# A change to a kernel

A Trainium2 kernel in Tile for eight cores. Each change is traced through the code before it is run; then its result is given, and at the end why.

## The inputs

From the reference program:

~~~python
D_MODEL = 1024
BATCH = 1
SEQ = 512
DEPTH = 1
HEAD_DIM = 64
N_SB = 4
N_MOBA = 4
N_FOX = 4
N_DSA = 4
BRANCH_W = 4 * HEAD_DIM
N_BRANCH = 4
Q_BLOCK = 128
MOBA_BLOCK = 256
MOBA_TOPK = 3
MOBA_Q_CHUNK = 32
DSA_TOPK = 256
IDX_HEADS = 8
IDX_DIM = 32
T5_BUCKETS = 32
T5_MAX_DIST = 128
D_FF = 2816
CONV_W = 3
RMS_EPS = 1e-6
NEG_BIG = -1e30
IN_SIZES = (
    [BRANCH_W] * 3
    + [BRANCH_W] * 3
    + [BRANCH_W] * 3 + [N_FOX]
    + [BRANCH_W, HEAD_DIM, HEAD_DIM]
    + [IDX_HEADS * IDX_DIM, IDX_DIM, IDX_HEADS]
)
P_IN = int(sum(IN_SIZES))
IN_SPLITS = tuple(int(v) for v in np.cumsum(IN_SIZES)[:-1])
kernel_name = "hybrid_gated_sb_moba_fox_dsa_trunk"
_drawn_inputs = setup_float32
def setup_float32(seed: int = 0) -> dict:
    key = jax.random.key(0)
    ks = jax.random.split(key, 14)
    nrm = jax.random.normal
    f32 = jnp.float32
    return {
        "x": nrm(ks[0], (BATCH, SEQ, D_MODEL), f32),
        "norm_mix_g": 1.0 + 0.02 * nrm(ks[1], (DEPTH, D_MODEL), f32),
        "norm_ffn_g": 1.0 + 0.02 * nrm(ks[2], (DEPTH, D_MODEL), f32),
        "norm_final_g": 1.0 + 0.02 * nrm(ks[3], (D_MODEL,), f32),
        "w_in": nrm(ks[4], (DEPTH, D_MODEL, P_IN), f32) * D_MODEL ** -0.5,
        "fox_b_f": 1.0 + 0.1 * nrm(ks[5], (DEPTH, N_FOX), f32),
        "t5_bias": 0.5 * nrm(ks[6], (T5_BUCKETS, N_MOBA + N_DSA), f32),
        "w_gate": nrm(ks[7], (DEPTH, N_BRANCH, D_MODEL, D_MODEL), f32) * D_MODEL ** -0.5,
        "w_branch": nrm(ks[8], (DEPTH, N_BRANCH, BRANCH_W, D_MODEL), f32) * BRANCH_W ** -0.5,
        "w_out": nrm(ks[9], (DEPTH, D_MODEL, D_MODEL), f32) * D_MODEL ** -0.5,
        "w_up": nrm(ks[10], (DEPTH, D_MODEL, 2 * D_FF), f32) * D_MODEL ** -0.5,
        "conv_w": nrm(ks[11], (DEPTH, CONV_W, 2 * D_FF), f32) * CONV_W ** -0.5,
        "conv_b": 0.01 * nrm(ks[12], (DEPTH, 2 * D_FF), f32),
        "w_down": nrm(ks[13], (DEPTH, D_FF, D_MODEL), f32) * D_FF ** -0.5,
    }
def setup_float32(seed=0):
    import zlib
    import numpy as np
    out = dict(_drawn_inputs(seed))
    spreads = {}
    factors = {'norm_mix_g': 3.132,
     'norm_ffn_g': 3.725,
     'norm_final_g': 2.994,
     'fox_b_f': 6.627,
     'conv_b': 7.883}
    for name, (base, spread) in spreads.items():
        noise = np.random.default_rng([zlib.crc32(name.encode()), seed]).standard_normal(out[name].shape)
        drawn = base * np.exp(spread * noise) if base else spread * noise
        out[name] = __import__('jax').numpy.asarray(drawn.astype(out[name].dtype))
    for name, factor in factors.items():
        out[name] = (out[name] * factor).astype(out[name].dtype)
    return out
def setup_inputs():
    return {k: jnp.asarray(v).astype(jnp.bfloat16) for k, v in setup_float32(0).items()}
~~~

## The kernel

This version passes the check below. Parts that the changes do not touch are left out, as marked.

~~~python
import math
import numpy as np
import ml_dtypes
import concourse.bass as bass
import concourse.tile as tile
from concourse import mybir
BF = mybir.dt.bfloat16
F32 = mybir.dt.float32
FR = mybir.dt.float32r
A = mybir.ActivationFunctionType
ALU = mybir.AluOpType
AX = mybir.AxisListType
G8 = [list(range(8))]
NEG = -1e30
D = 1024
S = 512
FF = 2816
FC = FF // 8
DELTA = 2.0 ** -100
# ... lines 20 to 25 stand in the diff
        "w_down": (None, eight, None),
    }
def _bucket(d):
    n = np.maximum(d, 0)
    nf = np.maximum(n, 1).astype(np.float32)
    large = 16 + (np.log(nf / np.float32(16)) / np.float32(math.log(8.0)) * np.float32(16)).astype(np.int32)
    large = np.minimum(large, 31)
    return np.where(n < 16, n, large)
def _consts():
    bf = ml_dtypes.bfloat16
    percore = np.zeros((8, 128, 576), np.float32)
    pp = np.arange(128)[:, None]
    for c in range(8):
        p = c % 2
        q64 = 2 * np.arange(64)[None, :] + p
        percore[c, :, 0:64] = np.where(pp >= q64, NEG, 0.0)
        key = np.arange(256)[None, :]
        percore[c, :, 64:320] = np.where(key > 2 * pp + p, NEG, 0.0)
        half = pp // 64
# ... lines 45 to 51 stand in the diff
    neg1 = -np.ones((128, 128))
    swap = np.where(j == (pp + 64) % 128, 1.0, 0.0)
# ... lines 54 to 59 stand in the diff
    for a in range(2):
        for q in range(128):
            sel[q, a, 2 * (q % 16) + a] = 1.0
    stk = np.zeros((128, 4, 2, 96))
    for r in range(4):
# ... lines 65 to 75 stand in the diff
            oh[c, b[ok], e * 1024 + ar[ok]] = 1.0
            oh[c, 32, e * 1024 + ar[~ok]] = NEG
    return percore.astype(bf), shared.astype(bf), oh.astype(bf)
def kernel(tc, ins, outs):
    nc = tc.nc
    out = outs[0]
    percore, shared, oh = _consts()
    percore_d = nc.inline_tensor(percore, name="percore_c")
    shared_d = nc.inline_tensor(shared, name="shared_c")
    oh_d = nc.inline_tensor(oh, name="onehot_c")
    pid = nc.sync.partition_id()
    hd = nc.sync.snap(pid // 2)
    par = nc.sync.snap(pid % 2)
    ppid = nc.gpsimd.partition_id()
    ppar = nc.gpsimd.snap(ppid % 2)
    tpid = nc.tensor.partition_id()
    tpar = nc.tensor.snap(tpid % 2)
    with tc.sbuf_pool(name="sb", bufs=1) as P, \
            tc.tile_pool(name="dr", bufs=1, space=bass.MemoryType.DRAM) as DR, \
            tc.psum_pool(name="ps", bufs=1) as PS:
        def mm(name):
            return PS.tile([128, 512], F32, name=name, tag="mm", bufs=3)
        def gtp(name):
            return PS.tile([128, 512], F32, name=name, tag="gt", bufs=1)
        def ixp(name):
            return PS.tile([128, 512], F32, name=name, tag="ix", bufs=3)
# ... lines 102 to 113 stand in the diff
        swapb = sh[:, 1152:1280]
        route = [sh[:, 1280:1408], sh[:, 1408:1536]]
        rsumb = sh[:, 1536:1664]
        eye2 = sh[:, 1664:1792]
# ... lines 118 to 125 stand in the diff
        ohs = P.tile([33, 2048], BF, name="ohs", tag="t_ohs", bufs=1)
        dma(out=ohs[:], in_=oh_d[bass.ds(pid, 1), :, :].rearrange("o p f -> (o p) f"))
        tab = P.tile([33, 8], BF, name="tab")
        nc.gpsimd.memset(tab[:], 1.0)
        dma(out=tab[0:32, 0:4], in_=ins["t5_bias"][:, 4:8])
        dma(out=tab[0:32, 4:5], in_=ins["t5_bias"][:, bass.ds(hd, 1)])
        wq = P.tile([128, 8, 641], BF, name="wq", tag="t_wq", bufs=1)
        wblk = lambda base, t, g: dma(out=wq[:, :, base + t * 64:base + (t + 1) * 64],
                                      in_=wiv[:, :, bass.ds(hd * 64 + (t * 768 + g * 256), 64)])
        for t in range(2):
            wblk(192, t, 1)
# ... lines 137 to 156 stand in the diff
        eps = P.tile([128, 1], F32, name="eps")
        nc.vector.memset(eps[:], 1e-6)
        c40 = P.tile([128, 1], F32, name="c40")
        nc.vector.memset(c40[:], 40.0)
        onec = P.tile([128, 1], BF, name="onec")
        nc.vector.memset(onec[:], 1.0)
# ... lines 163 to 167 left out
        gT = P.tile([128, 16], F32, name="gT")
        nc.vector.tensor_copy(gT[:, 0:8], gb[:, 0:8])
        wik = P.tile([128, 8, 3, 32], BF, name="wik", tag="t_wrep", bufs=1)
        for r in range(3):
            nc.gpsimd.tensor_copy(wik[:, :, r, :], wix[:, :, 256:288])
        eyef = P.tile([128, 128], F32, name="eyef")
        nc.gpsimd.tensor_copy(eyef[:], eye)
        wz = P.tile([128, S], BF, name="wz", tag="t_wz", bufs=1)
        nc.vector.memset(wz[:], 0.0)
        pwz = PS.tile([128, 512], F32, name="pwz", tag="tp", bufs=1)
        def warm(n):
# ... lines 179 to 240 stand in the diff
        for r in range(4):
            nc.tensor.matmul(pqs[0:96, r * 128:(r + 1) * 128], lhsT=stk[:, r, 0, :], rhs=qh[:], start=True, stop=False)
            nc.tensor.matmul(pqs[0:96, r * 128:(r + 1) * 128], lhsT=stk[:, r, 1, :], rhs=ql[:], start=False, stop=True)
        qst = P.tile([96, 8, 192], BF, name="qst")
        nc.gpsimd.memset(qst[:].rearrange("p g i -> p (g i)"), 0.0)
        nc.scalar.copy(qst[:, :, 64:128], pqs[0:96, :].rearrange("p (g i) -> p g i", g=8))
        R = P.tile([128, 4, 2, 256], F32, name="R", tag="t_R", bufs=1)
        iacc = [P.tile([128, 256], F32, name=f"iacc{g}") for g in range(2)]
        for r in range(4):
            pS = ixp(f"pS{r}")
# ... lines 251 to 257 stand in the diff
                wixr = P.tile([128, 8], F32, name="wixr")
                nc.scalar.copy(wixr[:], pw2[:, 0:8])
            nc.scalar.activation(R[:, r].rearrange("p e j -> p (e j)"), pS[:], A.Relu)
            for g in range(2):
                h = g * 4 + r
                if r == 0 and g == 1:
# ... lines 264 to 283 stand in the diff
            n, c0 = (1, 4) if e < 2 else (4, 0)
            nc.tensor.matmul(pu[0:n, :], lhsT=tab[:, c0:c0 + n], rhs=ohs[:, e * 512:(e + 1) * 512], start=True, stop=True)
            nc.scalar.copy(us[0:n, e // 2, (e % 2) * 512:(e % 2 + 1) * 512], pu[0:n, :])
        ud = DR.tile([5, 1024], BF, name="ud")
        dma(out=ud[0:4, :], in_=us[0:4, 1, :])
        dma(out=ud[4:5, :], in_=us[0:1, 0, :])
        udap = ud[:]
        def toep(offset, step, n):
            return bass.AP(udap.tensor, udap.offset + offset, [[step, n], [1, 512]])
        mbb = P.tile([128, S], BF, name="mbb", tag="t_mbb", bufs=1)
        dma(out=mbb[:], in_=toep(4 * 1024 + 1, 2, 128))
# ... lines 295 to 304 stand in the diff
        src = sc
        with tc.high_priority():
            for it in range(16):
                l8 = L[:, 1 + it * 8:9 + it * 8]
# ... lines 309 to 311 left out
                    src = wk
        swapf = P.tile([128, 128], F32, name="swapf")
        nc.gpsimd.tensor_copy(swapf[:], swapb)
# ... lines 315 to 322 stand in the diff
        csf = cst[:].rearrange("r m c -> r (m c)")
        for hf in range(2):
            dma(out=csf[hf * 4:hf * 4 + 3, 0:FC], in_=ins["conv_w"][0, :, bass.ds(pid * FC + hf * FF, FC)])
            dma(out=csf[hf * 4 + 3:hf * 4 + 4, 0:FC], in_=ins["conv_b"][:, bass.ds(pid * FC + hf * FF, FC)])
        gf = P.tile([128, 256], BF, name="gf")
        for q in range(4):
# ... lines 329 to 351 stand in the diff
        for j in range(4):
            nc.tensor.matmul(z(co[j], co[j] + wdt[j]), lhsT=kA[0:64, j * 128:(j + 1) * 128], rhs=qA[0:64, 64 * j:256], start=(j in (0, 2)), stop=False, skip_group_check=True)
            nc.tensor.matmul(z(co[j], co[j] + 64), lhsT=eye, rhs=sbm, start=False, stop=True, skip_group_check=True)
        e1 = P.tile([128, 640], F32, name="e1", tag="t_e1", bufs=1)
        sp = P.tile([128, 640], FR, name="sp", tag="t_sp", bufs=1)
        trif = P.tile([128, 2, 128], FR, name="trif")
        nc.gpsimd.tensor_copy(trif[:].rearrange("p a j -> p (a j)"), sh[:, 896:1152])
        w = P.tile([128, 640], BF, name="w", tag="t_w", bufs=1)
        for lo, hi in ((0, 512), (512, 640)):
            nc.scalar.activation(e1[:, lo:hi], z(lo, hi), A.Relu, bias=c40[:], scale=-1.0)
# ... lines 362 to 403 stand in the diff
            for j2 in range(j + 1, 4):
                o = 64 * (j2 - j)
                nc.tensor.matmul(z(co[j] + o, co[j] + wdt[j]), lhsT=trif[:, 1, :], rhs=sp[:, co[j2]:co[j2] + wdt[j2]], start=False, stop=(j2 == 3), skip_group_check=True)
        for lo, hi in ((0, 512), (512, 640)):
            nc.scalar.activation(w[:, lo:hi], z(lo, hi), A.Exp)
# ... lines 409 to 439 stand in the diff
            for k in range(8):
                nc.tensor.matmul(p_[:], lhsT=wg[:, b, k, :], rhs=xh[:, k, :], start=(k == 0), stop=(k == 7))
            gn = P.tile([128, S], F32, name=f"gn{b}", tag=("t_e1", "t_sp")[b % 2], bufs=1)
            nc.scalar.copy(gn[:], p_[:])
            nc.gpsimd.tensor_tensor(gn[:], gn[:], rb[:], op=ALU.mult)
# ... lines 445 to 460 stand in the diff
                nc.scalar.activation(pe[:, 0:n], pe[:, 0:n], A.Copy, scale=rc[:])
            else:
                nc.vector.tensor_scalar(pe[:, 0:n], pe[:, 0:n], rc[:], None, op0=ALU.mult)
            return pe
        def fxmb(which):
            pTs = P.tile([128, 4, 256], BF, name=f"pT{which}")
            for t in range(2):
# ... lines 468 to 474 stand in the diff
                    nc.tensor.matmul(ps[:, 0:n], lhsT=flip, rhs=mbb[:, 512 - n:512], start=False, stop=True)
                pe = soft_rows(ps, n, f"{which}{t}", True)
                pT = tp([128, 4, 128], f"pt{which}{t}")
                nb = n // 128
                for j in range(nb):
                    nc.tensor.transpose(pT[:, j, :], pe[:, j * 128:(j + 1) * 128], eye)
                nc.scalar.copy(pTs[:, 0:nb, t * 128:(t + 1) * 128], pT[:, 0:nb, :])
# ... lines 482 to 490 left out
        for hf in range(2):
            dma(out=wu[:, :, hf, :], in_=wuv[:, :, bass.ds(pid * FC + hf * FF, FC)])
        wd = P.tile([128, 3, D], BF, name="wd", tag="t_wq", bufs=1)
        dma(out=wd[:, 0:2, :], in_=ins["w_down"][0, 0:256, :].rearrange("(m p) c -> p m c", p=128))
        dma(out=wd[0:96, 2, :], in_=ins["w_down"][0, 256:352, :])
        ev1 = P.tile([64, 8, 3, 256], BF, name="ev1", tag="t_wqr", bufs=1)
        with tc.collective(replica_groups=G8, shared_outs=[ev1[:]], sems=1, stream="a") as cc:
# ... lines 498 to 506 stand in the diff
            cand = P.tile([128, 129], F32, name="cand")
            nc.vector.tensor_tensor(cand[:], L[:], pL[:, 128::-1], op=ALU.min)
            thr = P.tile([128, 1], F32, name="thr")
            nc.vector.reduce_max(thr[:], cand[:], axis=AX.X)
            km = P.tile([128, 256], BF, name="km")
            nc.vector.tensor_scalar(km[:], sc[:], thr[:], NEG, op0=ALU.is_lt, op1=ALU.mult)
            pTd = P.tile([128, 4, 2, 128], BF, name="pTd")
            for pr in range(2):
                ps = ixp(f"sd{pr}")
# ... lines 516 to 520 left out
                pT = PS.tile([128, 4, 128], BF, name=f"ptd{pr}", tag="ix", bufs=3)
# ... lines 522 to 529 left out
            for e in range(2):
                for j in range(4):
                    nc.tensor.matmul(po[e * 64:(e + 1) * 64, 0:128], lhsT=V[:, j, 192:256], rhs=pTd[:, j, :, e * 64:(e + 1) * 64],
                                     start=(j == 0), stop=(j == 3), tile_position=(0, e * 64))
            nc.vector.tensor_copy(pl2[:].rearrange("p a i -> p (a i)"), po[:, 0:128])
            ev2 = P.tile([128, 8, 2, 64], BF, name="ev2", tag="t_ev2", bufs=1)
            with tc.collective(replica_groups=G8, shared_outs=[ev2[:]], sems=1, stream="b") as cc:
# ... lines 537 to 542 stand in the diff
        acc = P.tile([128, S], F32, name="acc")
        for b in range(3):
            y = mm(f"y{b}")
            for t in range(2):
                for h in range(4):
                    nc.tensor.matmul(y[:, t * 256:(t + 1) * 256], lhsT=wb[:, b, h, :], rhs=ev1[:, 2 * h + t, b, :], start=(h == 0), stop=(h == 3))
            tb = P.tile([128, S], F32, name=f"tb{b}", tag=("t_fr", "t_fr2", "t_fr3")[b])
            accv = acc[:].rearrange("c (i t) -> c t i", t=2)
            dst = accv if b == 0 else tb[:].rearrange("c (t i) -> c t i", t=2)
            nc.vector.scalar_tensor_tensor(dst, th[:, b], 1.0, y[:].rearrange("c (t i) -> c t i", t=2), op0=ALU.add, op1=ALU.mult)
            if b > 0:
                nc.gpsimd.tensor_tensor(accv, accv, dst, op=ALU.add)
        y = mm("y3")
        mxa = P.tile([128, 2, 8, 256], BF, name="mxa", tag="t_xh", bufs=1)
# ... lines 557 to 572 stand in the diff
                cc.wait_inc(r, inc, acquire=[mxa[:, th_]])
        mhalf = P.tile([128, 1], F32, name="mhalf")
        nc.gpsimd.memset(mhalf[:], -0.5)
# ... lines 576 to 593 stand in the diff
            nc.scalar.copy(sr[:], pss[0:1, 0:256])
            sra = P.tile([8, 256], FR, name=f"sra{th_}")
            with tc.collective(replica_groups=G8, shared_outs=[sra[:]], sems=1, stream=f"e{th_}") as cc:
                (r,) = cc.sems
                inc = cc.remote_dma_broadcast_einops(sra[:], sr[:], remote_sem=r, repeat="R p f -> S (R p) f")
                cc.wait_inc(r, inc, acquire=[sra[:]])
            rst = P.tile([128, 256], F32, name=f"rst{th_}")
            rsts.append((sra, rst))
        hs = P.tile([128, 3, 2, S + 2], BF, name="hs", tag="t_R", bufs=1)
        nc.gpsimd.memset(hs[:, :, :, 0:2], 0.0)
# ... lines 604 to 610 stand in the diff
        for t in range(2):
            nc.gpsimd.tensor_copy(x2o[:, t], x2a[:, t, :, bass.ds(ppid * 32, 32)])
        def rstd2(t):
            sra, rst = rsts[t]
            pb = ixp(f"pb{t}")
            nc.tensor.matmul(pb[:, 0:256], lhsT=ones[0:8, :], rhs=sra[:], start=True, stop=True)
            nc.scalar.activation(rst[:], pb[:, 0:256], A.Ln, bias=eps[:])
            nc.scalar.activation(rst[:], rst[:], A.Exp, scale=-0.5)
        def up(t, m):
            n = MW[m]
            p_ = mm(f"pu{t}{m}")
# ... lines 622 to 642 left out
        def down(t):
            for a in range(2):
                for hf in range(2):
                    p_ = mm(f"pd{t}{a}{hf}")
# ... lines 647 to 654 left out
            with tc.collective(replica_groups=G8, shared_outs=[dr[:, t]], sems=1, stream=f"f{t}") as cc:
                (r,) = cc.sems
                inc = cc.remote_dma_broadcast_einops(dr[:, t], dn[:, t], remote_sem=r, rearrange="R (S p) t f -> S (R p) t f")
                cc.wait_inc(r, inc, acquire=[dr[:, t]])
        def final(t):
            yf = mm(f"yf{t}")
            for q in range(4):
# ... lines 662 to 665 left out
                for a in range(2):
                    nc.tensor.matmul(o, lhsT=sel[:, a, :], rhs=dr[:, t, a, q * 256:(q + 1) * 256], start=False, stop=(a == 1),
                                     skip_group_check=True, tile_position=(0, q * 32))
# ... lines 669 to 678 left out
            with tc.collective(replica_groups=G8, shared_outs=[foa[:, t]], sems=1, stream=f"g{t}") as cc:
                (r,) = cc.sems
                inc = cc.remote_dma_broadcast_einops(foa[:, t], fo[:], remote_sem=r, repeat="R p f -> S p R f")
                cc.wait_inc(r, inc, acquire=[foa[:, t]])
# ... lines 683 to 699 left out
~~~

## The check

Each version is built for the chip and then run in the instruction-level simulator with its race detector on. The run must end, and the outputs must be finite and agree with the reference within bounds. A version can fail by a data race, a semaphore race, a deadlock, NaN or inf, wrong values, a read of memory that it has not written, or a refusal by the build. The simulator fills memory that was never written with NaN and refuses most reads of bytes that still belong to an earlier tile. Tile gives a tile its slot at its first write; tiles of one tag take their slots in the order in which the code first writes them, while other ready work may be reordered; a deadlock over slots is found when the kernel is built.

## Change 1, to the kernel above

~~~diff
--- before.py
+++ after.py
@@ -20,6 +20,7 @@
 def input_shard_spec():
     eight = ("core_a", "core_b", "hbm")
     return {
+        "x": (None, eight, None),
         "w_gate": (None, None, None, eight),
         "w_branch": (None, None, None, eight),
         "w_out": (None, None, eight),
@@ -45,7 +46,7 @@
         i = pp % 64
         kk = half * 256 + key
         tie = np.where(half == 0, -key * DELTA, -256.0 * (key + 1) * DELTA)
-        percore[c, :, 320:576] = np.where(kk > 8 * i + c, NEG, tie)
+        percore[c, :, 320:576] = np.where(kk > 64 * c + i, NEG, tie)
     eye = np.eye(128)
     j = np.arange(128)[None, :]
     tri = np.where(pp >= j, -1.0, 0.0)
@@ -54,6 +55,7 @@
     r0 = np.where((pp < 64) & (pp % 64 == j % 64), 1.0, 0.0)
     r1 = np.where((pp >= 64) & (pp % 64 == j % 64), 1.0, 0.0)
     rsum = np.where(pp % 32 == j % 32, 1.0, 0.0)
+    le = np.where(pp <= j, 1.0, 0.0)
     flip = np.where(j == 127 - pp, 1.0, 0.0)
     flip64 = np.where((j // 64 == pp // 64) & (j % 64 == 63 - pp % 64), 1.0, 0.0)
     sel = np.zeros((128, 2, 32))
@@ -65,11 +67,11 @@
         for e in range(32):
             stk[r * 32 + e, r, 0, e] = stk[r * 32 + e, r, 0, 64 + e] = stk[r * 32 + e, r, 1, 32 + e] = 1.0
     shared = np.concatenate([eye, stk.reshape(128, 768), tri, neg1, swap, r0, r1, rsum, 2 * eye, flip, flip64,
-                             sel.reshape(128, 64)], axis=1)
+                             sel.reshape(128, 64), le], axis=1)
     oh = np.zeros((8, 33, 2048), np.float32)
     ar = np.arange(1024)
     for c in range(8):
-        for e, shift in enumerate((c % 2, c)):
+        for e, shift in enumerate((c % 2, 64 * c - 448)):
             dist = 511 - ar + shift
             b = _bucket(dist)
             ok = dist >= 0
@@ -102,12 +104,11 @@
         def tp(shape, name):
             return PS.tile(shape, BF, name=name, tag="tp", bufs=1)
         dma = nc.sync.dma_start
-        xt = P.tile([128, 4, D], BF, name="xt", tag="t_xt", bufs=1)
-        sh = P.tile([128, 2112], BF, name="sh")
+        xo = P.tile([64, D], BF, name="xo", tag="t_wds", bufs=1)
+        dma(out=xo[:], in_=ins["x"][0])
+        sh = P.tile([128, 2240], BF, name="sh")
         eye = sh[:, 0:128]
         nc.scalar.dma_start(out=eye, in_=shared_d[:, 0:128])
-        for a in range(4):
-            dma(out=xt[:, a, :], in_=ins["x"][0, a * 128:(a + 1) * 128, :])
         gb = P.tile([128, 16], BF, name="gb")
         nc.scalar.dma_start(out=gb[:, 0:8], in_=ins["norm_mix_g"][0].rearrange("(k p) -> p k", k=8))
         stk = sh[:, 128:896].rearrange("p (r t m) -> p r t m", r=4, t=2)
@@ -118,8 +119,9 @@
         flip, flip64 = sh[:, 1792:1920], sh[:, 1920:2048]
         sel = sh[:, 2048:2112].rearrange("p (a r) -> p a r", a=2)
         wiv = ins["w_in"][0].rearrange("(k p) c -> p k c", k=8)
-        wix = P.tile([128, 8, 296], BF, name="wix")
-        dma(out=wix[:], in_=wiv[:, :, 2692:2988])
+        wix = P.tile([128, 8, 296], BF, name="wix", tag="t_wix", bufs=1)
+        dma(out=wix[:, 0:4], in_=wiv[:, 0:4, 2692:2988])
+        dma(out=wix[:, 4:8], in_=wiv[:, 4:8, 2692:2988])
         dma(out=sh[:, 128:896], in_=shared_d[:, 128:896])
         pc = P.tile([128, 576], BF, name="pc")
         sbm, fxm, ixm = pc[:, 0:64], pc[:, 64:320], pc[:, 320:576]
@@ -137,20 +139,20 @@
             wblk(0, t, 0)
             if t == 0:
                 dma(out=pc[:], in_=percore_d[bass.ds(pid, 1), :, :].rearrange("o p f -> (o p) f"))
-        dma(out=sh[:, 896:2112], in_=shared_d[:, 896:2112])
+        dma(out=sh[:, 896:2240], in_=shared_d[:, 896:2240])
         wblk(192, 2, 1)
         dma(out=wq[:, :, 384:385], in_=wiv[:, :, bass.ds(hd + 2304, 1)])
         wblk(0, 2, 0)
         for t in range(3):
             wblk(385, t, 2)
         dma(out=wq[:, :, 577:641], in_=wiv[:, :, 2628:2692])
-        fb = P.tile([65, 1], BF, name="fb")
-        dma(out=fb[64:65, :], in_=ins["fox_b_f"][:, bass.ds(hd, 1)])
+        fb = P.tile([128, 1], BF, name="fb")
+        dma(out=fb[:], in_=ins["fox_b_f"][0, bass.ds(hd, 1)].partition_broadcast(128))
         wds = P.tile([128, 8, 320], BF, name="wds", tag="t_wds", bufs=1)
         dma(out=wds[:], in_=wiv[:, :, 2308:2628])
-        wg = P.tile([128, 4, 8, 128], BF, name="wg", tag="t_xt", bufs=1)
+        wg = P.tile([128, 4, 8, 128], BF, name="wg", tag="t_wg", bufs=1)
         dma(out=wg[:].rearrange("p b k c -> p (b k) c"), in_=ins["w_gate"][0].rearrange("b (k p) c -> p (b k) c", k=8))
-        wb = P.tile([64, 3, 4, 128], BF, name="wb")
+        wb = P.tile([64, 3, 4, 128], BF, name="wb", tag="t_wix", bufs=1)
         dma(out=wb[:].rearrange("p b h c -> p (b h) c"), in_=ins["w_branch"][0, 0:3].rearrange("b (h p) c -> p (b h) c", h=4))
         wbd = P.tile([128, 2, 128], BF, name="wbd")
         dma(out=wbd[:], in_=ins["w_branch"][0, 3].rearrange("(h p) c -> p h c", h=2))
@@ -179,62 +181,70 @@
             for _ in range(n):
                 nc.tensor.matmul(pwz[:], lhsT=wz[:, 0:128], rhs=wz[:], start=True, stop=True)
         warm(6)
-        xh = P.tile([128, 8, S], BF, name="xh", tag="t_xh", bufs=1)
-        xl = P.tile([128, 8, S], BF, name="xl", tag="t_xl", bufs=1)
-        pts = [PS.tile([128, 2, S], BF, name=f"pt{i}", tag=("mm", "mm", "mm", "gt")[i], bufs=(3, 3, 3, 1)[i]) for i in range(4)]
-        for a in range(4):
-            for k in range(8):
-                nc.tensor.transpose(pts[k // 2][:, k % 2, a * 128:(a + 1) * 128], xt[:, a, k * 128:(k + 1) * 128], eye)
-        warm(4)
-        xr = P.tile([128, 8, S], FR, name="xr", tag="t_xr", bufs=1)
+        pto = PS.tile([128, 2, S], BF, name="pto", tag="mm", bufs=3)
+        ptv = pto[:, 0, :].rearrange("p (k i) -> p k i", k=8)
         for k in range(8):
-            p_ = pts[k // 2][:, k % 2, :]
-            nc.scalar.activation(xh[:, k, :], p_, A.Copy, scale=gT[:, k:k + 1])
-            nc.vector.scalar_tensor_tensor(xl[:, k, :], p_, gT[:, k:k + 1], xh[:, k, :], op0=ALU.mult, op1=ALU.subtract)
+            nc.tensor.transpose(ptv[:, k, :], xo[:, k * 128:(k + 1) * 128], eye[0:64, 0:64])
+        warm(12)
+        xTo = P.tile([128, S], BF, name="xTo")
+        nc.scalar.copy(xTo[:], pto[:, 0, :])
+        xTa = P.tile([128, 8, 8, 64], BF, name="xTa", tag="t_xl", bufs=1)
+        with tc.collective(replica_groups=G8, shared_outs=[xTa[:]], sems=1, stream="x") as cc:
+            (r,) = cc.sems
+            inc = cc.remote_dma_broadcast_einops(xTa[:].rearrange("p r k i -> p r (k i)"), xTo[:], remote_sem=r, repeat="R p f -> S p R f")
+            cc.wait_inc(r, inc, acquire=[xTa[:]])
+        xgo = P.tile([128, 8, 64], F32, name="xgo", tag="t_xgo", bufs=1)
+        nc.vector.tensor_tensor(xgo[:], ptv, gT[:, 0:8].unsqueeze(2).to_broadcast([128, 8, 64]), op=ALU.mult)
+        msq = P.tile([64, 1], F32, name="msq")
+        rco = P.tile([64, 1], F32, name="rco")
+        junk = P.tile([64, D], BF, name="junk", tag="t_ev2", bufs=1)
+        nc.scalar.activation(junk[:], xo[:], A.Square, scale=1.0 / 32, accum_out=msq[:])
+        xho = P.tile([128, 8, 64], BF, name="xho")
+        xlo = P.tile([128, 8, 64], BF, name="xlo")
+        nc.vector.tensor_copy(xho[:], xgo[:])
+        nc.vector.tensor_tensor(xlo[:], xgo[:], xho[:], op=ALU.subtract)
+        nc.scalar.activation(rco[:], msq[:], A.Ln, bias=eps[0:64, :])
+        nc.scalar.activation(rco[:], rco[:], A.Exp, scale=-0.5)
+        kp = P.tile([128, 96], F32, name="kp")
+        nc.gpsimd.memset(kp[96:128, 0:32], 0.0)
+        rbo = kp[:, 32:96]
+        kpb = kp[:, 0:32].bitcast(BF)
+        prb = ixp("prb")
+        nc.tensor.matmul(prb[:, 0:64], lhsT=rco[:].to_broadcast([64, 128]), rhs=eyef[0:64, 0:64], start=True, stop=True)
+        nc.scalar.copy(rbo, prb[:, 0:64])
         def own2(x, k):
             return x[:, k, :].rearrange("p (i r) -> p i r", r=2)[:, :, bass.ds(tpar, 1)].rearrange("p i r -> p (i r)")
-        def proj(o, w_of, x_of):
-            for hl, x in enumerate((xh, xl)):
-                for k in range(8):
-                    nc.tensor.matmul(o, lhsT=w_of(k), rhs=x_of(x, k), start=(hl == 0 and k == 0), stop=(hl == 1 and k == 7))
+        def proj(o, w_of):
+            for k in range(8):
+                for hl, x in enumerate((xho, xlo)):
+                    nc.tensor.matmul(o, lhsT=w_of(k), rhs=x[:, k, :], start=(hl == 0 and k == 0), stop=(hl == 1 and k == 7))
+        xr = P.tile([128, 8, S], FR, name="xr", tag="t_xr", bufs=1)
         def projr(o, w_of, x_of):
             for k in range(8):
                 nc.tensor.matmul(o, lhsT=w_of(k), rhs=x_of(xr, k), start=(k == 0), stop=(k == 7))
         full = lambda x, k: x[:, k, :]
-        own8 = lambda x, k: x[:, k, :].rearrange("p (i r) -> p i r", r=8)[:, :, bass.ds(tpid, 1)].rearrange("p i r -> p (i r)")
-        for k in range(8):
-            nc.scalar.activation(xr[:, k, :], pts[k // 2][:, k % 2, :], A.Copy, scale=gT[:, k:k + 1])
-        ms = P.tile([128, 4], F32, name="ms")
-        rcol = P.tile([128, 4], F32, name="rcol")
-        junk = P.tile([128, D], BF, name="junk", tag="t_ev2", bufs=1)
-        for a in range(4):
-            nc.scalar.activation(junk[:], xt[:, a, :], A.Square, scale=1.0 / 32, accum_out=ms[:, a:a + 1])
-        nc.scalar.activation(rcol[:], ms[:], A.Ln, bias=eps[:])
-        nc.scalar.activation(rcol[:], rcol[:], A.Exp, scale=-0.5)
-        wqr = P.tile([128, 8, 386], FR, name="wqr", tag="t_wqr", bufs=1)
-        nc.gpsimd.memset(wqr[:, :, 385:386].bitcast(F32), 0.0)
-        for c0, c1 in ((192, 320), (0, 128), (320, 385), (128, 192)):
-            nc.gpsimd.tensor_copy(wqr[:, :, c0:c1], wq[:, :, c0:c1])
         pk = ixp("pk")
-        for hl, x in enumerate((xh, xl)):
-            for k in range(8):
-                nc.tensor.matmul(pk[0:96, :], lhsT=wik[:, k].rearrange("p r e -> p (r e)"), rhs=x[:, k, :], start=(hl == 0 and k == 0), stop=(hl == 1 and k == 7))
-                if hl == 0:
-                    warm(1)
-        kst = P.tile([96, S], BF, name="kst")
-        kt = P.tile([96, S], BF, name="kt")
-        nc.scalar.copy(kst[0:64, :], pk[0:64, :])
-        nc.vector.tensor_copy(kt[64:96, :], pk[64:96, :])
-        nc.vector.tensor_tensor(kst[64:96, :], pk[64:96, :], kt[64:96, :], op=ALU.subtract)
+        proj(pk[0:96, 0:64], lambda k: wik[:, k].rearrange("p r e -> p (r e)"))
+        kn = P.tile([96, 64], F32, name="kn")
+        kt = P.tile([96, 64], BF, name="kt")
+        nc.vector.tensor_tensor(kn[:], pk[0:96, 0:64], rbo[0:96, :], op=ALU.mult)
+        nc.vector.tensor_copy(kt[:], kn[:])
+        nc.vector.tensor_copy(kpb[0:64, :], kn[0:64, :])
+        nc.vector.tensor_tensor(kpb[64:96, :], kn[64:96, :], kt[64:96, :], op=ALU.subtract)
+        kra = P.tile([128, 8, 96], F32, name="kra", tag="t_ev2", bufs=1)
+        with tc.collective(replica_groups=G8, shared_outs=[kra[:]], sems=1, stream="k") as cc:
+            (r,) = cc.sems
+            inc = cc.remote_dma_broadcast_einops(kra[:], kp[:], remote_sem=r, repeat="R p f -> S p R f")
+            cc.wait_inc(r, inc, acquire=[kra[:]])
         pq = ixp("pq")
         for g in range(2):
-            proj(pq[:, g * 64:(g + 1) * 64], lambda k: wix[:, k, g * 128:(g + 1) * 128], own8)
+            proj(pq[:, g * 64:(g + 1) * 64], lambda k: wix[:, k, g * 128:(g + 1) * 128])
         qh = P.tile([128, 128], BF, name="qh")
         ql = P.tile([128, 128], BF, name="ql")
         nc.scalar.copy(qh[:], pq[:, 0:128])
         nc.vector.tensor_tensor(ql[:], pq[:, 0:128], qh[:], op=ALU.subtract)
         pw = ixp("pw")
-        proj(pw[0:8, 0:64], lambda k: wix[:, k, 288:296], own8)
+        proj(pw[0:8, 0:64], lambda k: wix[:, k, 288:296])
         wT = P.tile([8, 2, 64], F32, name="wT")
         nc.vector.tensor_copy(wT[:], pw[0:8, 0:64].unsqueeze(1).to_broadcast([8, 2, 64]))
         pqs = ixp("pqs")
@@ -251,7 +261,7 @@
             for g in range(2):
                 for hf in range(2):
                     nc.tensor.matmul(pS[:, g * 256:(g + 1) * 256], lhsT=qst[:, r * 2 + g, 64 * (1 - hf):64 * (1 - hf) + 128],
-                                     rhs=kst[:, hf * 256:(hf + 1) * 256], start=(hf == 0), stop=(hf == 1))
+                                     rhs=kra[0:96, hf * 4:(hf + 1) * 4, 0:32].bitcast(BF), start=(hf == 0), stop=(hf == 1))
             if r == 0:
                 pw2 = ixp("pw2")
                 nc.tensor.matmul(pw2[:, 0:8], lhsT=wT[:].rearrange("h a i -> h (a i)"), rhs=eyef[0:8, 0:8], start=True, stop=True)
@@ -264,20 +274,30 @@
                     nc.vector.tensor_scalar(iacc[g][:], R[:, r, g], wixr[:, h:h + 1], None, op0=ALU.mult)
                 else:
                     nc.vector.scalar_tensor_tensor(iacc[g][:], R[:, r, g], wixr[:, h:h + 1], ixm if r == 0 else iacc[g][:], op0=ALU.mult, op1=ALU.add)
-        prb = ixp("prb")
+        xh = P.tile([128, 8, S], BF, name="xh", tag="t_xh", bufs=1)
+        for k in range(8):
+            nc.scalar.activation(xr[:, k, :].rearrange("p (r i) -> p r i", r=8), xTa[:, :, k, :], A.Copy, scale=gT[:, k:k + 1])
+        for k in range(8):
+            nc.vector.tensor_scalar(xh[:, k, :].rearrange("p (r i) -> p r i", r=8), xTa[:, :, k, :], gT[:, k:k + 1], None, op0=ALU.mult)
+        xro = P.tile([128, 8, 64], FR, name="xro")
+        nc.scalar.copy(xro[:], xgo[:])
+        wqr = P.tile([128, 8, 448], FR, name="wqr", tag="t_wqr", bufs=1)
+        for c0, c1 in ((192, 320), (0, 128), (320, 384), (128, 192)):
+            nc.gpsimd.tensor_copy(wqr[:, :, c0:c1], wq[:, :, c0:c1])
+        xcT = P.tile([128, 8, 64], BF, name="xcT")
+        nc.gpsimd.tensor_copy(xcT[:], xTa[:, :, bass.ds(ppid, 1), :].rearrange("p r k i -> p r (k i)"))
+        rb = P.tile([128, S], F32, name="rb")
+        nc.gpsimd.tensor_copy(rb[:].rearrange("p (r i) -> p r i", r=8), kra[:, :, 32:96])
+        prc = ixp("prc")
         for a in range(4):
-            nc.tensor.matmul(prb[:, a * 128:(a + 1) * 128], lhsT=rcol[:, a:a + 1].to_broadcast([128, 128]), rhs=eyef[:], start=True, stop=True)
-        rb = P.tile([128, S], F32, name="rb")
-        nc.scalar.copy(rb[:], prb[:])
+            nc.tensor.matmul(prc[:, a:a + 1], lhsT=rb[0:1, a * 128:(a + 1) * 128], rhs=eyef[0:1, 0:1], start=True, stop=True)
+        rcol = P.tile([128, 4], F32, name="rcol")
+        nc.scalar.copy(rcol[:], prc[:, 0:4])
         rq2 = P.tile([128, 256], F32, name="rq2")
         nc.gpsimd.tensor_scalar(rq2[:], rb[:].rearrange("p (i r) -> p i r", r=2)[:, :, bass.ds(ppar, 1)].rearrange("p i r -> p (i r)"),
                                 0.125, None, op0=ALU.mult)
         rq8 = P.tile([128, 64], F32, name="rq8")
-        nc.gpsimd.tensor_scalar(rq8[:], rb[:].rearrange("p (i r) -> p i r", r=8)[:, :, bass.ds(ppid, 1)].rearrange("p i r -> p (i r)"),
-                                0.125, None, op0=ALU.mult)
-        rbh = P.tile([128, 256], F32, name="rbh")
-        for hf in range(2):
-            nc.gpsimd.tensor_copy(rbh[hf * 64:(hf + 1) * 64, :], rb[hf * 64:(hf + 1) * 64, hf * 256:(hf + 1) * 256])
+        nc.gpsimd.tensor_scalar(rq8[:], rbo, 0.125, None, op0=ALU.mult)
         us = P.tile([4, 2, 1024], BF, name="us", tag="t_us", bufs=1)
         for e in range(4):
             pu = mm(f"pu{e}")
@@ -295,10 +315,9 @@
         dsb = P.tile([128, 2, S], BF, name="dsb")
         for pr in range(2):
             for e in range(2):
-                dma(out=dsb[e * 64:(e + 1) * 64, pr, :], in_=toep((pr * 2 + e) * 1024 + 7, 8, 64))
+                dma(out=dsb[e * 64:(e + 1) * 64, pr, :], in_=toep((pr * 2 + e) * 1024, 1, 64))
         sc = P.tile([128, 256], F32, name="sc")
         nc.vector.tensor_tensor(sc[:], iacc[0][:], iacc[1][:], op=ALU.add)
-        nc.vector.tensor_tensor(sc[:], sc[:], rbh[:], op=ALU.mult)
         wk = P.tile([128, 256], F32, name="wk")
         L = P.tile([128, 129], F32, name="L")
         nc.gpsimd.memset(L[:, 0:1], 3e38)
@@ -315,8 +334,6 @@
         dma(out=gb[:, 8:16], in_=ins["norm_ffn_g"][0].rearrange("(k p) -> p k", k=8))
         wo = P.tile([128, 8, 128], BF, name="wo")
         dma(out=wo[:], in_=ins["w_out"][0].rearrange("(k p) c -> p k c", k=8))
-        xc = P.tile([128, 4, 128], BF, name="xc")
-        dma(out=xc[:], in_=ins["x"][0].rearrange("(a p) d -> p a d", p=128)[:, :, bass.ds(pid * 128, 128)])
         MW = (128, 128, 96)
         cst = P.tile([8, 3, 128], BF, name="cst")
         nc.gpsimd.memset(cst[:], 0.0)
@@ -329,23 +346,25 @@
             dma(out=gf[q * 32:(q + 1) * 32, :],
                 in_=ins["norm_final_g"][q * 256:(q + 1) * 256].partition_broadcast(32))
         kA = P.tile([128, S], FR, name="kA")
-        kB = P.tile([97, S], FR, name="kB")
+        kB = P.tile([64, S], FR, name="kB")
         qA = P.tile([128, 256], FR, name="qA")
-        qB = P.tile([97, 256], FR, name="qB")
-        nc.gpsimd.memset(kB[64:97, :].bitcast(F32), 0.0)
-        nc.gpsimd.memset(qB[64:97, :].bitcast(F32), 1.0)
+        qB = P.tile([64, 256], FR, name="qB")
         p_ = mm("pkA")
         projr(p_[:], lambda k: wqr[:, k, 192:320], full)
-        nc.vector.tensor_tensor(kA[:], p_[:], rb[:], op=ALU.mult)
+        kar = P.tile([128, S], F32, name="kar", tag="t_fr", bufs=1)
+        nc.scalar.copy(kar[:], p_[:])
+        nc.gpsimd.tensor_tensor(kA[:], kar[:], rb[:], op=ALU.mult)
         p_ = mm("pqA")
         projr(p_[:, 0:256], lambda k: wqr[:, k, 0:128], own2)
-        nc.vector.tensor_tensor(qA[:], p_[:, 0:256], rq2[:], op=ALU.mult)
+        qar = P.tile([128, 256], F32, name="qar")
+        nc.scalar.copy(qar[:], p_[:, 0:256])
+        nc.gpsimd.tensor_tensor(qA[:], qar[:], rq2[:], op=ALU.mult)
         def pv(o_ps, vcol, rhs_of, widths):
             for j in range(4):
                 lo = widths[j]
                 nc.tensor.matmul(o_ps[0:64, lo:256], lhsT=V[:, j, vcol:vcol + 64], rhs=rhs_of(j), start=(j == 0), stop=(j == 3))
         pl1 = P.tile([64, 3, 256], BF, name="pl1")
-        zt = (mm("z0"), mm("z1"))
+        zt = (mm("z0"), ixp("z1"))
         co = (0, 256, 512, 448)
         wdt = (256, 192, 128, 64)
         z = lambda lo, hi: zt[lo // 512][:, lo % 512:lo % 512 + hi - lo]
@@ -362,42 +381,27 @@
             nc.scalar.activation(e1[:, lo:hi], e1[:, lo:hi], A.Exp, bias=c40[:], scale=-1.0)
             nc.scalar.activation(e1[:, lo:hi], e1[:, lo:hi], A.Ln, bias=1.0)
             nc.vector.tensor_tensor(sp[:, lo:hi], e1[:, lo:hi], z(lo, hi), op=ALU.max)
-        p_ = mm("pkB")
-        projr(p_[0:66, :], lambda k: wqr[:, k, 320:386], full)
-        kraw = P.tile([65, S], F32, name="kraw")
-        nc.scalar.copy(kraw[:], p_[0:65, :])
-        nc.gpsimd.tensor_tensor(kB[0:64, :], kraw[0:64, :], rb[0:64, :], op=ALU.mult)
-        fr = P.tile([65, S], F32, name="fr", tag="t_fr", bufs=1)
-        fr2 = P.tile([65, S], F32, name="fr2", tag="t_fr2", bufs=1)
-        fr3 = P.tile([65, S], F32, name="fr3", tag="t_fr3", bufs=1)
-        fbf = P.tile([65, 1], F32, name="fbf")
-        nfb = P.tile([65, 1], F32, name="nfb")
-        r64 = slice(64, 65)
-        nc.gpsimd.tensor_copy(fbf[r64, :], fb[r64, :])
-        nc.gpsimd.tensor_scalar(nfb[r64, :], fb[r64, :], -1.0, None, op0=ALU.mult)
-        nc.gpsimd.tensor_tensor(fr[r64, :], kraw[r64, :], rb[r64, :], op=ALU.mult)
-        nc.scalar.activation(fr2[r64, :], fr[r64, :], A.Abs, bias=fbf[r64, :])
-        nc.scalar.activation(fr2[r64, :], fr2[r64, :], A.Exp, scale=-1.0)
-        nc.scalar.activation(fr2[r64, :], fr2[r64, :], A.Ln, bias=1.0)
-        nc.scalar.activation(fr3[r64, :], fr[r64, :], A.Relu, bias=nfb[r64, :], scale=-1.0)
-        nc.gpsimd.tensor_tensor(fr[r64, :], fr3[r64, :], fr2[r64, :], op=ALU.add)
-        zz = P.tile([65, 1], F32, name="zz")
-        nc.vector.tensor_scalar(zz[r64, :], L[r64, 128:129], 0.0, None, op0=ALU.mult)
-        nc.vector.tensor_tensor_scan(fr3[r64, :], fr[r64, :], fr[r64, :], zz[r64, :], op0=ALU.add, op1=ALU.bypass)
-        nc.gpsimd.tensor_copy(kB[r64, :], fr3[r64, :])
-        nc.gpsimd.tensor_tensor(fr2[r64, :], fr3[r64, :], kB[r64, :], op=ALU.subtract)
-        nc.scalar.copy(kB[96:97, :], fr2[r64, :])
-        p_ = mm("pqB")
-        projr(p_[0:64, 0:256], lambda k: wqr[:, k, 128:192], own2)
-        qraw = P.tile([64, 256], F32, name="qraw")
-        nc.scalar.copy(qraw[:], p_[0:64, 0:256])
-        nc.gpsimd.tensor_tensor(qB[0:64, :], qraw[:], rq2[0:64, :], op=ALU.mult)
         V = P.tile([128, 4, 256], BF, name="V")
+        fcol = P.tile([128, 4], F32, name="fcol")
+        fe = P.tile([128, 4], F32, name="fe")
+        fbf = P.tile([128, 1], F32, name="fbf")
+        nc.gpsimd.tensor_copy(fbf[:], fb[:])
         for a in range(4):
             p_ = mm(f"pv{a}")
             for k in range(8):
-                nc.tensor.matmul(p_[:, 0:256], lhsT=xh[:, k, a * 128:(a + 1) * 128], rhs=wq[:, k, 385:641], start=(k == 0), stop=(k == 7))
-            nc.scalar.activation(V[:, a, :], p_[:, 0:256], A.Copy, scale=rcol[:, a:a + 1])
+                nc.tensor.matmul(p_[:, 0:257], lhsT=xh[:, k, a * 128:(a + 1) * 128], rhs=wq[:, k, 384:641], start=(k == 0), stop=(k == 7))
+            nc.scalar.activation(V[:, a, :], p_[:, 1:257], A.Copy, scale=rcol[:, a:a + 1])
+            nc.scalar.activation(fcol[:, a:a + 1], p_[:, 0:1], A.Identity, scale=rcol[:, a:a + 1], bias=fbf[:])
+        nc.scalar.activation(fe[:], fcol[:], A.Abs)
+        nc.scalar.activation(fe[:], fe[:], A.Exp, scale=-1.0)
+        nc.scalar.activation(fe[:], fe[:], A.Ln, bias=1.0)
+        nc.scalar.activation(fcol[:], fcol[:], A.Relu, scale=-1.0)
+        nc.gpsimd.tensor_tensor(fcol[:], fcol[:], fe[:], op=ALU.add)
+        spb = P.tile([128, 4, 128], FR, name="spb")
+        nc.gpsimd.tensor_copy(spb[:], fcol[:].unsqueeze(2).to_broadcast([128, 4, 128]))
+        cum = P.tile([128, S], FR, name="cum", tag="t_xgo", bufs=1)
+        nc.gpsimd.tensor_copy(cum[:, 0:128], sh[:, 2112:2240])
+        nc.gpsimd.tensor_copy(cum[:, 128:S], onec[:].to_broadcast([128, S - 128]))
         for j in range(4):
             zj = z(co[j], co[j] + wdt[j])
             nc.tensor.matmul(zj, lhsT=trif[:, 0, :], rhs=sp[:, co[j]:co[j] + wdt[j]], start=False, stop=(j == 3), skip_group_check=True)
@@ -409,31 +413,34 @@
         po = mm("po_sb")
         pv(po, 0, lambda j: w[:, co[j]:co[j] + wdt[j]], (0, 64, 128, 192))
         nc.scalar.copy(pl1[:, 0, :], po[0:64, 0:256])
+        nc.gpsimd.tensor_copy(wqr[:, :, 384:448], wds[:, :, 256:320])
+        p_ = mm("pkB")
+        projr(p_[:], lambda k: wqr[:, k, 320:448], full)
+        kraw = P.tile([64, S], F32, name="kraw", tag="t_fr3", bufs=1)
+        nc.scalar.copy(kraw[:], p_[0:64, :])
         kD = P.tile([128, S], FR, name="kD")
-        wdr = P.tile([128, 8, 384], FR, name="wdr", tag="t_wdr", bufs=1)
-        nc.gpsimd.tensor_copy(wdr[:, :, 256:320], wds[:, :, 256:320])
-        nc.gpsimd.tensor_copy(wdr[:, :, 320:384], wds[:, :, 256:320])
-        nc.gpsimd.tensor_copy(wdr[:, :, 0:256], wds[:, :, 0:256])
-        p_ = mm("pkD")
-        projr(p_[:], lambda k: wdr[:, k, 256:384], full)
-        kdr = P.tile([128, S], F32, name="kdr")
-        nc.scalar.copy(kdr[:], p_[:])
+        kdr = P.tile([128, S], F32, name="kdr", tag="t_fr2", bufs=1)
+        nc.scalar.copy(kdr[0:64, :], p_[64:128, :])
+        nc.scalar.copy(kdr[64:128, :], p_[64:128, :])
+        nc.gpsimd.tensor_tensor(kB[:], kraw[:], rb[0:64, :], op=ALU.mult)
+        p_ = mm("pqB")
+        projr(p_[0:64, 0:256], lambda k: wqr[:, k, 128:192], own2)
+        qraw = P.tile([64, 256], F32, name="qraw")
+        nc.scalar.copy(qraw[:], p_[0:64, 0:256])
+        nc.gpsimd.tensor_tensor(qB[0:64, :], qraw[:], rq2[0:64, :], op=ALU.mult)
         nc.gpsimd.tensor_tensor(kD[:], kdr[:], rb[:], op=ALU.mult)
+        wdr = P.tile([128, 8, 256], FR, name="wdr", tag="t_wdr", bufs=1)
+        nc.gpsimd.tensor_copy(wdr[:], wds[:, :, 0:256])
         qD = P.tile([128, 2, 128], FR, name="qD")
         nc.gpsimd.memset(qD[:].bitcast(F32), 0.0)
         p_ = mm("pqD")
         for pr in range(2):
-            projr(p_[:, pr * 64:(pr + 1) * 64], lambda k: wdr[:, k, pr * 128:(pr + 1) * 128], own8)
+            for k in range(8):
+                nc.tensor.matmul(p_[:, pr * 64:(pr + 1) * 64], lhsT=wdr[:, k, pr * 128:(pr + 1) * 128], rhs=xro[:, k, :], start=(k == 0), stop=(k == 7))
         for e in range(2):
             q = slice(e * 64, (e + 1) * 64)
             nc.vector.tensor_tensor(qD[q, :, q], p_[q, 0:128].rearrange("p (a i) -> p a i", a=2),
                                     rq8[q, :].unsqueeze(1).to_broadcast([64, 2, 64]), op=ALU.mult)
-        pcv = PS.tile([128, 3, 8], BF, name="pcv", tag="ix", bufs=3)
-        for m in range(3):
-            nc.tensor.transpose(pcv[:, m, :], cst[:, m, :], eye[0:8, 0:8])
-        cv = P.tile([128, 3, 2, 4], F32, name="cv")
-        nc.scalar.copy(cv[:].rearrange("p m h j -> p (m h j)"), pcv[:].rearrange("p m r -> p (m r)"))
-        cdg = P.tile([128, 3, 3, 128], BF, name="cdg", tag="t_wds", bufs=1)
         th = P.tile([128, 4, 2, 256], BF, name="th", tag="t_ohs", bufs=1)
         for b in range(4):
             p_ = gtp(f"pg{b}")
@@ -445,16 +452,13 @@
             if b < 3:
                 nc.scalar.activation(th[:, b], gn[:].rearrange("c (i t) -> c t i", t=2), A.Tanh, scale=0.5)
             else:
-                nc.scalar.activation(th[:, b].rearrange("c t i -> c (t i)").rearrange("c (r i) -> c r i", r=8),
-                                     gn[:].rearrange("c (i r) -> c r i", r=8), A.Tanh, scale=0.5)
+                nc.scalar.activation(th[:, b].rearrange("c t i -> c (t i)"), gn[:], A.Tanh, scale=0.5)
         def soft_rows(ps, n, name, act_norm, tag="t_pe"):
-            m = P.tile([128, 1], F32, name=name + "m")
             nm = P.tile([128, 1], F32, name=name + "nm")
             ssum = P.tile([128, 1], F32, name=name + "s")
             rc = P.tile([128, 1], F32, name=name + "r")
             pe = P.tile([128, 512], BF, name=name + "p", tag=tag, bufs=2)
-            nc.vector.reduce_max(m[:], ps[:, 0:n], axis=AX.X)
-            nc.vector.tensor_scalar(nm[:], m[:], -1.0, None, op0=ALU.mult)
+            nc.vector.reduce_max(nm[:], ps[:, 0:n], axis=AX.X, negate=True)
             nc.scalar.activation(pe[:, 0:n], ps[:, 0:n], A.Exp, bias=nm[:], accum_out=ssum[:])
             nc.vector.reciprocal(rc[:], ssum[:])
             if act_norm:
@@ -468,7 +472,9 @@
                 n = 256 * (t + 1)
                 ps = mm(f"s{which}{t}")
                 if which == "fx":
-                    nc.tensor.matmul(ps[:, 0:n], lhsT=qB[0:97, t * 128:(t + 1) * 128], rhs=kB[0:97, 0:n], start=True, stop=False)
+                    nc.tensor.matmul(ps[:, 0:n], lhsT=qB[:, t * 128:(t + 1) * 128], rhs=kB[:, 0:n], start=True, stop=False)
+                    for a in range(n // 128):
+                        nc.tensor.matmul(ps[:, a * 128:n], lhsT=spb[:, a, :], rhs=cum[:, 0:n - a * 128], start=False, stop=False)
                     nc.tensor.matmul(ps[:, n - 256:n], lhsT=eye, rhs=fxm, start=False, stop=True)
                 else:
                     nc.tensor.matmul(ps[:, 0:n], lhsT=qA[64:128, t * 128:(t + 1) * 128], rhs=kA[64:128, 0:n], start=True, stop=False)
@@ -498,9 +504,6 @@
             (r,) = cc.sems
             inc = cc.remote_dma_broadcast_einops(ev1[:], pl1[:], remote_sem=r, repeat="R p b f -> S p R b f")
             cc.wait_inc(r, inc, acquire=[ev1[:]])
-        for hm in range(3):
-            for j in range(3):
-                nc.gpsimd.tensor_scalar(cdg[:, hm, j, :], eye, cv[:, hm % 3, hm // 3, j:j + 1], None, op0=ALU.mult)
         with tc.high_priority():
             pL = ixp("pL")
             nc.tensor.matmul(pL[:, 0:129], lhsT=swapf[:], rhs=L[:], start=True, stop=True)
@@ -537,6 +540,15 @@
                 (r,) = cc.sems
                 inc = cc.remote_dma_broadcast_einops(ev2[:], pl2[:], remote_sem=r, repeat="R p b f -> S p R b f")
                 cc.wait_inc(r, inc, acquire=[ev2[:]])
+        pcv = PS.tile([128, 3, 8], BF, name="pcv", tag="ix", bufs=3)
+        for m in range(3):
+            nc.tensor.transpose(pcv[:, m, :], cst[:, m, :], eye[0:8, 0:8])
+        cv = P.tile([128, 3, 2, 4], F32, name="cv")
+        nc.scalar.copy(cv[:].rearrange("p m h j -> p (m h j)"), pcv[:].rearrange("p m r -> p (m r)"))
+        cdg = P.tile([128, 3, 3, 128], BF, name="cdg", tag="t_wds", bufs=1)
+        for hm in range(3):
+            for j in range(3):
+                nc.gpsimd.tensor_scalar(cdg[:, hm, j, :], eye, cv[:, hm % 3, hm // 3, j:j + 1], None, op0=ALU.mult)
         nc.vector.tensor_copy(gT[:, 8:16], gb[:, 8:16])
         for k in range(8):
             nc.vector.tensor_scalar(wu[:, k].rearrange("p a c -> p (a c)"), wu[:, k].rearrange("p a c -> p (a c)"), gT[:, 8 + k:9 + k], None, op0=ALU.mult)
@@ -557,16 +569,14 @@
         x2a = P.tile([128, 2, 8, 256], BF, name="x2a", tag="t_xl", bufs=1)
         for th_ in range(2):
             yh = y[:, th_ * 256:(th_ + 1) * 256]
-            ir = slice(th_ * 32, (th_ + 1) * 32)
+            rr = slice(th_ * 4, (th_ + 1) * 4)
+            tr = slice(th_ * 256, (th_ + 1) * 256)
             for pr in range(2):
-                nc.tensor.matmul(yh, lhsT=wbd[:, pr, :], rhs=ev2[:, :, pr, ir], start=(pr == 0), stop=(pr == 1))
+                nc.tensor.matmul(yh, lhsT=wbd[:, pr, :], rhs=ev2[:, rr, pr, :], start=(pr == 0), stop=(pr == 1))
             t3 = P.tile([128, 256], F32, name=f"t3{th_}")
-            nc.vector.scalar_tensor_tensor(t3[:].rearrange("c (r i) -> c r i", r=8),
-                                           th[:, 3].rearrange("c t i -> c (t i)").rearrange("c (r i) -> c r i", r=8)[:, :, ir], 1.0,
-                                           yh.rearrange("c (r i) -> c r i", r=8), op0=ALU.add, op1=ALU.mult)
+            nc.vector.scalar_tensor_tensor(t3[:], th[:, 3].rearrange("c t i -> c (t i)")[:, tr], 1.0, yh, op0=ALU.add, op1=ALU.mult)
             mx = P.tile([128, 256], BF, name=f"mx{th_}")
-            nc.vector.tensor_tensor(mx[:].rearrange("c (i r) -> c r i", r=8), t3[:].rearrange("c (r i) -> c r i", r=8),
-                                    acc[:, th_ * 256:(th_ + 1) * 256].rearrange("c (i r) -> c r i", r=8), op=ALU.add)
+            nc.vector.tensor_tensor(mx[:], t3[:], acc[:, tr], op=ALU.add)
             with tc.collective(replica_groups=G8, shared_outs=[mxa[:, th_]], sems=1, stream=f"c{th_}") as cc:
                 (r,) = cc.sems
                 inc = cc.remote_dma_broadcast_einops(mxa[:, th_], mx[:], remote_sem=r, repeat="R p f -> S p R f")
@@ -576,18 +586,17 @@
         rsts = []
         for th_ in range(2):
             px = mm(f"px{th_}")
-            for a in range(2):
-                nc.tensor.matmul(px[:, a * 128:(a + 1) * 128], lhsT=xc[:, 2 * th_ + a, :], rhs=eye2, start=(a == 0), stop=False, skip_group_check=True)
             for k in range(8):
-                nc.tensor.matmul(px[:, 0:256], lhsT=wo[:, k, :], rhs=mxa[:, th_, k, :], start=False, stop=(k == 7), skip_group_check=True)
+                nc.tensor.matmul(px[:, 0:256], lhsT=wo[:, k, :], rhs=mxa[:, th_, k, :], start=(k == 0), stop=(k == 7))
             x2 = P.tile([128, 256], BF, name=f"x2{th_}")
-            nc.vector.tensor_scalar(x2[:], px[:, 0:256], 0.5, None, op0=ALU.mult)
+            nc.vector.scalar_tensor_tensor(x2[:].rearrange("p (r i) -> p r i", r=4), px[:, 0:256].rearrange("p (r i) -> p r i", r=4), 0.5,
+                                           xcT[:, th_ * 4:(th_ + 1) * 4, :], op0=ALU.mult, op1=ALU.add)
             with tc.collective(replica_groups=G8, shared_outs=[x2a[:, th_]], sems=1, stream=f"d{th_}") as cc:
                 (r,) = cc.sems
                 inc = cc.remote_dma_broadcast_einops(x2a[:, th_], x2[:], remote_sem=r, repeat="R p f -> S p R f")
                 cc.wait_inc(r, inc, acquire=[x2a[:, th_]])
             sq = P.tile([128, 256], BF, name=f"sq{th_}")
-            nc.scalar.activation(sq[:], px[:, 0:256], A.Square, scale=0.5 / 32)
+            nc.scalar.activation(sq[:], x2[:], A.Square, scale=1.0 / 32)
             pss = ixp(f"pss{th_}")
             nc.tensor.matmul(pss[0:1, 0:256], lhsT=onec[:], rhs=sq[:], start=True, stop=True)
             sr = P.tile([1, 256], FR, name=f"sr{th_}")
@@ -604,7 +613,7 @@
         act = P.tile([128, 3, S], BF, name="act", tag="t_us", bufs=1)
         dn = P.tile([128, 2, 2, D], BF, name="dn", tag="t_wdr", bufs=1)
         dr = P.tile([128, 2, 2, D], BF, name="dr", tag="t_xnb", bufs=1)
-        foa = P.tile([128, 2, 8, 256], BF, name="foa", tag="t_xt", bufs=1)
+        foa = P.tile([128, 2, 8, 256], BF, name="foa", tag="t_wg", bufs=1)
         rsumf = P.tile([128, 128], F32, name="rsumf")
         nc.gpsimd.tensor_copy(rsumf[:], rsumb)
         x2o = P.tile([128, 2, 8, 32], BF, name="x2o", tag="t_wz", bufs=1)
~~~

### Trace

1. The hunks in order:
- The shard spec gives `x` eight ways, 64 rows per core. The index mask becomes `kk > 64 * c + i`. `le` is appended to `shared`, and the DSA one-hot shift becomes `64 * c - 448`.
- `xo` [64, D] replaces `xt` and takes tag t_wds. `sh` widens to 2240. `wix` and `wb` share t_wix, `wg` and `foa` share t_wg, and `fb` has 128 partitions.
- The front end transposes only its own rows into `pto` (tag mm) and gathers `xTa` (t_xl, stream "x"). It normalises its own index keys into `kp`, which are gathered as `kra` (t_ev2, stream "k").
- `xr`, `xh`, `rb`, `rcol` and `xcT` are derived from the gathers, and `rq8` from the local `rbo`. The `dsb` offsets change.
- `kB`/`qB` lose rows 64 to 96. `z1` moves to tag ix. The forget gate comes from the V matmul and is accumulated through `spb`/`cum`. `kD` comes out of the pkB matmul.
- `pcv`/`cdg` move later. Branch 3, `mx` and `x2` use plain token order.

2. Are the constants laid out as sliced? Widths: eye 128, stk to 896, tri 1024, neg1 1152, swap 1280, r0 1408, r1 1536, rsum 1664, 2*eye 1792, flip 1920, flip64 2048, sel 2112, le 2240. `dma(out=sh[:, 896:2240]...)` loads le, and `cum[:, 0:128]` reads 2112:2240. The widths agree.

3. Own transpose: `nc.tensor.transpose(ptv[:, k, :], xo[:, k*128:(k+1)*128], eye[0:64, 0:64])` gives [128,64] bf16 for each k from 0 to 7, filling 512 elements of `pto[:, 0, :]`. `xTo` copies all 512, so nothing unwritten is read. After the gather `xTa[p, r, k, i]` = x[64r+i, 128k+p]. Then `xr[:, k, :]` viewed as (r i) receives `xTa[:, :, k, :]`, which is token order, so `own2` with stride 2 still selects the parity queries.

4. Could `kp` be sent with unwritten bytes? Columns 0:32 as bf16 are written as `kpb[0:64]`, `kpb[64:96]`, and rows 96:128 by the memset. Columns 32:96 are written by `nc.scalar.copy(rbo, prb[:, 0:64])` on 128 partitions. Every byte has a writer. `prb` is rco[n] on every row: lhsT broadcasts rco over M and the rhs is an identity.

5. Index scores: `proj` starts at (hl 0, k 0) and stops at (hl 1, k 7), now k outer, so first and last still coincide with the flags. `pk` rows 0:64 give high parts, and rows 64:96 give `kn - kt`, the low part. Both inputs of that subtract start at partition 64, so the quadrant hazard of the Trainium skill's VectorE page does not arise. The moving operand `kra[0:96, hf*4:(hf+1)*4, 0:32].bitcast(BF)` is 4×64 = 256 keys, starting at token 0 or 256. Query rows are tokens 64c+i, as the mask assumes. Keys are already scaled, so dropping `rbh` is consistent.

6. Is rstd right everywhere? `rb` takes `kra[:, :, 32:96]`, eight blocks of 64, written on all partitions. `prc[:, a:a+1]` is rb[0, a*128+m]·1, four disjoint columns, no accumulation, so each start flag clearing bits costs nothing. `rq8` reads the local `rbo`, matching the own queries in `xro`.

7. DSA bias: row p of `toep(..., 1, 64)` holds ar = p+j. flip64 sends row i to p = 63-i, so ar = 63-i+j and dist = 511-ar+64c-448 = 64c+i-j. For c=0, i=0, j=0 it is 0; for c=7, i=63 it is 511-j. The largest index is 63+511 = 574, below 1024. The values are right.

8. Slot reuse: could a sync DMA wait on work that needs a later sync DMA? `wds` waits for `xo`, read by Square and by the transposes, which need the `eye` DMA on the scalar queue. `wb` waits for `wix`, read by `wik`, pq and pw. Those need `xho`/`xlo` from `xgo`, hence `gT` from `gb`, also loaded by scalar. None depends on `wds`, `wb` or a gather, so no cycle shows there.
   t_ev2 goes junk, kra, ev2; junk has no later reader. t_xl goes xTa then x2a, after the xr, xh and xcT reads. t_xgo goes xgo then cum, after `xro`. t_fr goes to `kar`, t_fr2 to `kdr`, t_fr3 to `kraw`, each finished before its `tb`.

9. PSUM: z0 holds one mm bank while pv0..pv3 rotate through the other two. z1 holds one of three ix banks and is freed by the w Exp. `pL`, `sd` and `pcv` follow in code order with two banks left. No allocation here waits on a consumer of itself.

10. Forget gate: does `rhs=wq[:, k, 384:641]` align? Column 384 is the f weight and 385 onward is V, so `p_[:, 1:257]` is V and `p_[:, 0:1]` is f; 257 fp32 fit a bank. `fcol` becomes relu(-f) after `fe` has taken Abs, so the sum is softplus(-f). The matmul `ps[:, a*128:n]` adds sum over p of fcol[p,a]·cum[p,j]. In the first 128 columns `le` admits p<=j, and later columns are all ones. For t=0 a runs 0,1; for t=1 a=3 covers columns 384:512. This is the inclusive cumulative sum the old kB row held. The qB matmul with start spans 0:n, so later adds meet set bits, and matmuls complete in program order according to the Trainium skill's TensorE page.
    Is precision enough? f now uses bf16 `xh` rather than `xr`. With gate spread near 3, error per token is some thousandths, and random errors over a local window stay a few hundredths. That is tolerable but not free.

11. kB/kD: `wqr[:, :, 384:448]` is written from `wds[:, :, 256:320]` before the pkB `projr` over 320:448. Output rows 0:64 are the fox keys and 64:128 the DSA keys. ScalarE copies the latter to both halves of `kdr`, quadrant-aligned. The fx matmul reads `qB[:]` on 64 rows, all written by `nc.gpsimd.tensor_tensor(qB[0:64, :]...)`. GpSimd operands here (`kar`, `qar`, `kraw`, `rb`) are all SBUF, as that engine requires.

12. Output side: `rhs=ev2[:, rr, pr, :]` is 4×64 tokens of half th_. `th[:, 3]` is now written in token order, and `acc` is token order, so `mx` is too. `xcT[:, r, i]` = x[64r+i, 128c+p], with core c's own column block. `x2` = 0.5·px + x equals the former (2x + px)/2. `sq` squares bf16 `x2`, a small rounding difference.

13. Space: the main terms are -3072 wb, -4096 wdr, -4096 kraw and kdr, +1984 wqr, +2048 each for xgo, xro and spb, and about 1 KiB each for xTo, xho, xlo, qar and kra's growth. The net is near zero. `negate=True` on `reduce_max` is a builder argument the Trainium skill does not describe; its meaning fits `nm`. Left-out lines that might still use `ins["x"]` cannot be judged.

14. Forecast: no fault was followed to failure. The riskiest new access is the read of `kra` as bf16 keys and fp32 rstd, closed by `cc.wait_inc(r, inc, acquire=[kra[:]])` and the full coverage of `kp`. Residual risk is numerical (the forget gate) or a build rule on a new operand form. The version is expected to pass.

Verdict before the run: it passes the check (chance of passing: 80 in 100).

### Result

The version passed the check.

## Why change 1 passed

A near version produced NaN or inf:

~~~text
concourse.bass_interp.WorkerFailure: Worker process crashed during simulation: 6 (exit code 1)
Worker 6 raised bass_rust.NonfiniteError: kp_218 has 128 nan elements, 0.5208333333333333%
~~~

From that version to this one (the hunks that bear on the fault; 2 others are left out):

~~~diff
--- before.py
+++ after.py
@@ -206,7 +206,8 @@
         nc.scalar.activation(rco[:], msq[:], A.Ln, bias=eps[0:64, :])
         nc.scalar.activation(rco[:], rco[:], A.Exp, scale=-0.5)
-        kp = P.tile([128, 192], BF, name="kp")
-        nc.gpsimd.memset(kp[96:128, 0:64], 0.0)
-        rbo = kp[:, 64:192].bitcast(F32)
+        kp = P.tile([128, 96], F32, name="kp")
+        nc.gpsimd.memset(kp[96:128, 0:32], 0.0)
+        rbo = kp[:, 32:96]
+        kpb = kp[:, 0:32].bitcast(BF)
         prb = ixp("prb")
         nc.tensor.matmul(prb[:, 0:64], lhsT=rco[:].to_broadcast([64, 128]), rhs=eyef[0:64, 0:64], start=True, stop=True)
@@ -229,7 +230,7 @@
         nc.vector.tensor_tensor(kn[:], pk[0:96, 0:64], rbo[0:96, :], op=ALU.mult)
         nc.vector.tensor_copy(kt[:], kn[:])
-        nc.vector.tensor_copy(kp[0:64, 0:64], kn[0:64, :])
-        nc.vector.tensor_tensor(kp[64:96, 0:64], kn[64:96, :], kt[64:96, :], op=ALU.subtract)
-        kra = P.tile([128, 8, 192], BF, name="kra", tag="t_ev2", bufs=1)
+        nc.vector.tensor_copy(kpb[0:64, :], kn[0:64, :])
+        nc.vector.tensor_tensor(kpb[64:96, :], kn[64:96, :], kt[64:96, :], op=ALU.subtract)
+        kra = P.tile([128, 8, 96], F32, name="kra", tag="t_ev2", bufs=1)
         with tc.collective(replica_groups=G8, shared_outs=[kra[:]], sems=1, stream="k") as cc:
             (r,) = cc.sems
~~~

The place that broke in the near version is `kp`, which packs bf16 index keys beside fp32 values of 1/rms in one tile so that a single push carries both. `kp = P.tile([128, 96], F32, name="kp")` keeps it right: the fp32 half is stored at its own type, and only the keys go through `kpb = kp[:, 0:32].bitcast(BF)`.

The near version declared `kp = P.tile([128, 192], BF, name="kp")` and wrote `rbo` through an fp32 bitcast. 128/(128×192) is 0.5208333…%, so the simulator counted elements as bf16, the dtype of `kp[:]`, the view through which the push reads the tile without a bitcast. Every fp32 value was then judged as two bf16 numbers. The low half holds only mantissa bits, and if bits 14 to 7 are all ones it reads as NaN or inf. `prb` repeats each token's value on all 128 partitions, so 128 NaNs are most likely one token's low half on core 5.

With F32 the reverse misreading is harmless: two bf16 keys seen as one fp32 take their exponent from the upper key, which is finite. The bf16 count comes from the message. The near version moved the same bytes, so a chip would likely be unharmed (not run).

The trace in hindsight. The outcome was right, but only part of the real risk was closed. Step 4 decided it by proving that "Every byte has a writer". That is necessary, yet by the printed lines the near version also wrote every byte of `kp` and still failed, so coverage was not what separated the two. Step 14 came close with `kra`, the gathered copy of the `kp` that the message names, read as bf16 keys and fp32 values, but closed it with the wait and that coverage; the dtype of the view `kp[:]` that the push reads was never tested.

The step 13 total recounts to near zero. The run settles its doubt about `negate=True`, which rested on a guess, and the precision doubt in step 10 for these inputs. Step 13's remark on unseen uses of `ins["x"]` rested on left-out lines.

To carry over. When a change packs two dtypes into one tile through `bitcast`, check the dtype of each view through which the tile is read, which the simulator's finite check uses: fp32 values read through a bf16 view can show NaN in their low halves, while finite bf16 pairs read through an fp32 view stay finite.
